# A change to a kernel

A Trainium2 kernel in raw Bass. Each change is traced through the code before it is run; then its result is given, and at the end why.

## The inputs

From the reference program:

~~~python
D_MODEL = 1024
BATCH = 1
SEQ = 256
DEPTH = 1
PLE_DIM = 256
EPS = 1e-6
SSD_HEADS = 16
SSD_HEAD_DIM = 64
SSD_INNER = SSD_HEADS * SSD_HEAD_DIM
SSD_GROUPS = 2
SSD_STATE = 64
SSD_CONV = 4
SSD_CHUNK = 128
SSD_CONV_CH = SSD_INNER + 2 * SSD_GROUPS * SSD_STATE
ATT_HEADS = 16
ATT_HEAD_DIM = 64
ATT_INNER = ATT_HEADS * ATT_HEAD_DIM
MOBA_BLOCK = 256
MOBA_TOPK = 3
MOBA_QCHUNK = 16
ROPE_THETA = 10000.0
IN_SPLITS = (SSD_INNER, SSD_CONV_CH, SSD_HEADS, ATT_INNER, ATT_INNER, ATT_INNER, D_MODEL, D_MODEL)
IN_WIDTH = 7440
N_GROUPS = 4
EXPERTS_PER_GROUP = 8
TOPK_IN_GROUP = 2
D_EXPERT = 256
HY_WIDTH = 512
HY_ORDER = 2
SHORT_CONV = 3
FILTER_EMB = 33
FILTER_HIDDEN = 64
DECAY_TARGET = 1e-2
FAST_DECAY = 0.3
SLOW_DECAY = 1.5
MIN_DECAY = math.log(DECAY_TARGET) / SLOW_DECAY
MAX_DECAY = math.log(DECAY_TARGET) / FAST_DECAY
MLA_HEADS = 8
QK_NOPE = 64
QK_ROPE = 32
QK_DIM = QK_NOPE + QK_ROPE
V_DIM = 64
Q_LORA = 384
KV_LORA = 256
ATTN_WIDTH = MLA_HEADS * V_DIM
def setup_inputs(seed=0):
    out = dict(first_inputs(seed))
    for name, value in second_inputs(seed + 1).items():
        if name != "x":
            out[name + "_2"] = value
    return out
def setup_inputs(seed=0):
    import zlib
    import numpy as np
    out = dict(_drawn_inputs(seed))
    spreads = {}
    factors = {'b_router_group': 8.0,
     'b_router_expert': 3.567,
     'ple_norm_w': 6.897,
     'g_norm_2': 8.0,
     'b_gate_2': 8.0,
     'b_short_2': 8.0,
     'b_f1_2': 8.0,
     'freq_1_2': 8.0,
     'b_f2_2': 8.0,
     'freq_2_2': 8.0,
     'hy_bias_2': 3.079,
     'g_cq_2': 64.0,
     'g_ckv_2': 64.0,
     'g_qn_2': 64.0,
     'g_kn_2': 64.0}
    for name, (base, spread) in spreads.items():
        noise = np.random.default_rng([zlib.crc32(name.encode()), seed]).standard_normal(out[name].shape)
        drawn = base * np.exp(spread * noise) if base else spread * noise
        out[name] = __import__('jax').numpy.asarray(drawn.astype(out[name].dtype))
    for name, factor in factors.items():
        out[name] = (out[name] * factor).astype(out[name].dtype)
    return out
~~~

## The kernel

This version passes the check below. Parts that the changes do not touch are left out, as marked.

~~~python
import math
from contextlib import ExitStack
import numpy as np
import concourse.bass as bass
from concourse import mybir
F32 = mybir.dt.float32
F32R = mybir.dt.float32r
I32 = mybir.dt.int32
U32 = mybir.dt.uint32
ALU = mybir.AluOpType
ACT = mybir.ActivationFunctionType
AX = mybir.AxisListType
L = 256
D = 1024
# ... lines 15 to 20 left out
TWO_PI = 2.0 * math.pi
PI_A = 6.28125
PI_B = float(np.float32(np.round((TWO_PI - PI_A) * 2.0 ** 20) / 2.0 ** 20))
PI_C = float(np.float32(TWO_PI - PI_A - PI_B))
PI_MAX = 3.1415925
# ... lines 26 to 32 stand in the diff
    one = {}
    one["ident"] = np.eye(128)
    one["tri"] = (p[:, None] <= p[None, :]) * 1.0
    one["mneg"] = np.where(p[None, :] >= p[:, None], 0.0, -1e30)
    causal = np.where(p[None, :] <= p[:, None], 0.0, -1e30)
    one["matt"] = np.concatenate([causal, np.zeros((128, 128)), causal], axis=1)
    one["iota"] = np.tile(np.arange(8.0), (128, 1))
    half = np.arange(32, dtype=np.float32)
    one["invf"] = np.tile(np.float32(10000.0) ** (-half / np.float32(32)), (128, 1))
    one["ones"] = np.ones((128, 4))
    one["mhalf"] = np.full((128, 4), -0.5)
    two = {}
    t = np.arange(L, dtype=np.float64)
    th = 2.0 * np.pi * (t + 0.5) / 512.0
# ... lines 47 to 59 stand in the diff
    two["decay"] = tile(np.exp(-tt * deltas)[turned])
    inv = 10000.0 ** (-np.arange(0, 32, 2) / 32.0)
    ang = t[:, None] * inv[None, :]
    two["cos2"] = tile(np.cos(ang))
    two["sin2"] = tile(np.sin(ang))
    f = np.linspace(1e-4, 15.0, 16)
    an = (2.0 * np.pi / L) * t[:, None] * f[None, :]
    z = np.concatenate([tt, np.cos(an), -np.sin(an)], axis=-1)
    zt = np.zeros((128, 256))
    zt[:33] = z[turned].T
    two["zT"] = zt
    three = np.concatenate([np.tile(np.arange(64.0), (128, 1)), np.tile(np.eye(64), (2, 1))], axis=1)
    cat = lambda spec, d: np.concatenate([d[n] for n, _ in spec], axis=1).astype(np.float32)
    return cat(CONSTS, one), cat(CONSTS1, one), cat(CONSTS2, two), three.astype(np.float32)
# ... lines 74 to 79 left out
class Queue:
    def __init__(self, sem):
        self.sem, self.n, self.ops, self.seen = sem, 0, [], {}
    def do(self, fn, *after, inc=1):
        need = {}
        flat = list(after)
        while flat:
# ... lines 87 to 89 left out
            elif t is not None:
# ... lines 91 to 104 left out
        self.do(fn, after, inc=0)
    def emit(self, eng):
        for waits, fn, inc in self.ops:
            for s, v in waits:
                eng.wait_ge(s, v)
            if fn is None:
# ... lines 111 to 114 left out
def program(nc, A, out):
    ctx = ExitStack()
    with ctx:
        sem = lambda name: ctx.enter_context(nc.semaphore(name))
        sb = lambda name, shape, dt=F32: ctx.enter_context(nc.sbuf_tensor(name, shape, dt))
        PE, AC, DV, PO = (Queue(sem(n)) for n in ("s_pe", "s_act", "s_dve", "s_pool"))
# ... lines 121 to 124 left out
        with ExitStack() as other:
            WHf, WLf, HDhf, HDlf, arena_r, cv_r, sg_r, XN_r = (
                other.enter_context(nc.sbuf_tensor(n + "o", shape, F32 if dt is F32R else F32R))
                for n, shape, dt in shared)
        WH, WL, HDh, HDl, arena, cv_, sg_, XN = (sb(n, shape, dt) for n, shape, dt in shared)
        HD_, HDf = (HDh, HDl), (HDhf, HDlf)
        raw = sb("raw", [128, NRAW, SLOT])
        HT = tuple(sb(n, [128, 8, L], F32R) for n in ("HTh", "HTl"))
        rt_ = sb("rt_", [128, 2048])
        PV = cv_[:, 512:1024]
        X = sb("X", [128, 2, D])
        c1 = sb("c1", [128, sum(n for _, n in CONSTS + CONSTS1)])
        C = {}
# ... lines 138 to 161 left out
        def bank():
            i = bset[0][bpos[0] % len(bset[0])]
            bpos[0] += 1
            return take(i)
        def dma(q, dst, src, s, *after):
# ... lines 167 to 169 left out
            else:
                q.do(lambda e: e.dma_start(dst, src).then_inc(s, 16), *after, inc=0)
        groups = {}
        def load(group, dst, src, *after, q=None):
            if group not in groups:
                groups[group] = [sem("d_" + group), 0]
# ... lines 176 to 217 left out
        def fetch():
            while fetched[0] < len(plan):
                d = plan[fetched[0]]
                if d["before"] is not None and d["before"] not in drained:
# ... lines 222 to 230 left out
        def ahead():
            while len(split) < len(order):
                d = plan[order[len(split)]]
                if d["reads"] is not None and d["reads"] >= len(freed):
                    break
                if any(j is not None and j not in drained for j in d["direct"]):
                    break
                room = [freed[d["reads"]] if d["reads"] is not None else None]
                room += [drained[j] for j in d["direct"] if j is not None]
                c, n = d["c"], d["n"]
                hi, lo = (x[:, d["slot"], 0:c * n] for x in (WH, WL))
                rv = raws[d["buf"]][:, 0:c * n]
                th = AC.do(lambda e, hi=hi, rv=rv: e.activation(hi, rv, ACT.Copy), d["arrived"], room)
                tl = DV.do(lambda e, hi=hi, lo=lo, rv=rv: e.tensor_tensor(lo, rv, hi.bitcast(F32), ALU.subtract), th,
                           room)
                drained[order[len(split)]] = tl
                split.append([tuple(x.rearrange("p (c n) -> p c n", c=c) for x in (hi, lo)), tl])
                fetch()
# ... lines 249 to 255 left out
        def wtiles(w, kc, c0, c1_):
            per = min(kc, SLOT // (c1_ - c0))
            tiles = []
            for a in range(0, kc, per):
                b = min(kc, a + per)
                pair, tok = wslot(w, c0, a)
                tiles += [(tuple(x[:, j, :] for x in pair), tok, j == b - a - 1) for j in range(b - a)]
            return tiles
# ... lines 264 to 267 left out
        for t_ in range(2):
# ... lines 269 to 286 left out
        def mm(out_, lhsT, rhs, start, stop, *after, inc=0):
            return PE.do(lambda e: e.matmul(out_, lhsT, rhs, start=start, stop=stop, skip_group_check=True),
                         *after, inc=inc)
# ... lines 290 to 298 left out
        def tt(out_, a, b, op, *after):
            return DV.do(lambda e: e.tensor_tensor(out_, a, b, op), *after)
# ... lines 301 to 313 left out
        def gemm(lhs, tiles, n, after, n0=0):
            kc = len(tiles)
            bk = [bank() for _ in range(2)]
            for c, (w, wt, last) in enumerate(tiles):
                for t in range(2):
                    l = tuple(x[:, c, t * 128:t * 128 + 128] for x in lhs)
                    tok = mm3(bk[t][1][:, 0:n], l, tuple(x[:, n0:n0 + n] for x in w), c == 0, c == kc - 1,
                              wt, at(after, c), bk[t][2] if c == 0 else None, inc=last and t == 1)
                if last:
                    done_with(tok)
            return bk, tok
        fills = []
        def products(lhs, weight, n, after, then, turned=False):
            w, kc, c0, c1_ = weight
# ... lines 328 to 346 left out
        def step(n):
            while n and fills:
                if next(fills[0], 0) == 0:
                    fills.pop(0)
                else:
                    n -= 1
# ... lines 353 to 359 left out
        def channels(w, c0, width, after):
            per = SLOT // width
            bk = [bank() for _ in range(0, width, 128)]
            toks = [None] * len(bk)
# ... lines 364 to 380 left out
        def free(b, *toks):
            bfree[b[0]] = list(toks)
        st = [sm(8) for _ in range(2)]
        stn = [0]
        def rms_scale(parts, width, *after, junk, prev=None):
            stn[0] ^= 1
            ss = st[stn[0]][:, 0:len(parts)]
            toks = []
# ... lines 389 to 400 left out
        def transposed(dst, src, kc, w, *after, dfree=None, turned=False):
            toks = Each()
            for c0 in range(0, kc, 2):
                b = bank()
                m = min(2, kc - c0)
                for c in range(c0, c0 + m):
                    for t in range(2):
                        o_ = (c - c0) * 256
# ... lines 409 to 426 left out
        def rms_rows(src, *after, nfree=None):
            sc, t = rms_scale([src[:, 0, :], src[:, 1, :]], D, *after, nfree, junk=[XN[:, 0, :], XN[:, 1, :]])
            return [act(XN[:, 0, :], src[:, 0, :], ACT.Copy, t, scale=sc[:, 0:1]),
                    ts(XN[:, 1, :], src[:, 1, :], sc[:, 1:2], None, ALU.mult, None, t)]
# ... lines 431 to 444 left out
        w_in, wso, wao, wo, w2, wpl, wpg, wuq, wukv, whn, wa2, wo2 = (m2(n) for n in (
# ... lines 446 to 448 left out
        def halves(w, kc, c0=0, n=512, m=2):
# ... lines 450 to 453 left out
        for c0 in (2320, 3344, 2832, 3856, 4368, 4880, 0, 512):
            halves(w_in, 8, c0, m=1)
        halves(w_in, 8, 5392, m=4)
        for w in (wao, wso, wo):
            halves(w, 8)
        for e_ in range(33):
# ... lines 460 to 480 left out
        for t_ in range(2):
# ... lines 482 to 501 left out
        for i, n in enumerate(("b_f1_2", "freq_1_2", "b_f2_2", "freq_2_2")):
            load("late", rows2[i:i + 1, :], A[n])
        t_n = rms_rows(X, loaded("x"))
        t_h = rows_T(anw, t_n, loaded("anw"))
        ahead()
        b = bank()
# ... lines 508 to 518 left out
        ta = [ts(ang[:, i, :], C["invf"], posf[:, i:i + 1], None, ALU.mult, None, t, loaded("c1")) for i in range(2)]
# ... lines 520 to 525 left out
        Q = arena[:, o:o + 2048].rearrange("p (t d) -> p t d", t=2); o += 2048
# ... lines 527 to 538 left out
        O = Q
        conv = cv_[:, :].rearrange("p (j l) -> p j l", j=4)
        cfree = [None] * 4
        t_xbc = [None] * 10
        dt_bk = None
        for q0, q1 in ((1024, 1536), (1536, 2048), (2048, 2320)):
            got = channels(w_in, q0, q1 - q0, t_h)
            ahead()
            for j, (b, tok) in list(enumerate(got))[::-1 if len(got) == 3 else 1]:
                g = (q0 - 1024) // 128 + j
                if g == 10:
                    dtT = sg_[0:16, 0:256]
                    t_dtT = act(dtT, b[1][0:16, 0:256], ACT.Copy, tok)
                    free(b, t_dtT)
                    continue
                u, cv = b[1][:, 0:256], conv[:, g % 4, :]
                k = act(cv, u, ACT.Identity, tok, cfree[g % 4], t_col, scale=cw[:, 3, g:g + 1], bias=cb[:, g:g + 1])
                for s in (1, 2, 3):
                    k = stt(cv[:, s:L], u[:, 0:L - s], cw[:, 3 - s, g:g + 1], cv[:, s:L], ALU.mult, ALU.add, k)
                free(b, k)
                cfree[g % 4] = t_xbc[g] = act(XBC[:, g, :], cv, ACT.Silu, k)
        rtmp = rt_[:, :].rearrange("p (j l) -> p j l", j=4)
        rfree = [None] * 2
        t_q = []
        t_k = []
        def project_rope(c0, dst, col, toks, dfree=None):
            tiles = wtiles(w_in, 8, c0, c0 + 512)
            bk, tok = gemm(HT, tiles, 512, t_h)
            ahead()
            for t_ in range(2):
                ps = bk[t_][1][:, :].rearrange("p (h d) -> p h d", d=64)
                x1, x2 = ps[:, :, 0:32], ps[:, :, 32:64]
                co = cosv[:, t_, :].unsqueeze(1).to_broadcast([128, 8, 32])
                si = sinv[:, t_, :].unsqueeze(1).to_broadcast([128, 8, 32])
                ov = dst[:, t_, col:col + 512].rearrange("p (h d) -> p h d", d=64)
                rt = [rtmp[:, 2 * t_ + i // 2, (i % 2) * 256:(i % 2) * 256 + 256].rearrange("p (h d) -> p h d", d=32)
                      for i in range(4)]
                f_ = rfree[t_]
                a = tt(rt[0], x1, co, ALU.mult, tok, t_cos, f_)
                b_ = tt(rt[1], x2, si, ALU.mult, tok, t_sin, f_)
                c_ = tt(rt[2], x2, co, ALU.mult, tok, t_cos, f_)
                d_ = tt(rt[3], x1, si, ALU.mult, tok, t_sin, f_)
                free(bk[t_], d_)
                e_ = tt(ov[:, :, 0:32], rt[0], rt[1], ALU.subtract, a, b_, dfree)
                g_ = tt(ov[:, :, 32:64], rt[2], rt[3], ALU.add, c_, d_, dfree)
                rfree[t_] = g_
                toks += [e_, g_]
        def project(w, c0, dst, col, f, toks, lhs, kc, after, *more, n=512):
            tiles = wtiles(w, kc, c0, c0 + n)
            bk, tok = gemm(lhs, tiles, n, after)
            ahead()
            for t_ in range(2):
                if f is None:
                    k = copy(dst[:, t_, col:col + n], bk[t_][1][:, 0:n], tok, *more)
                else:
                    k = act(dst[:, t_, col:col + n], bk[t_][1][:, 0:n], f, tok, *more)
                free(bk[t_], k)
                toks.append(k)
        project_rope(2320 + 0, Q, 0, t_q)
        project_rope(3344 + 0, K, 0, t_k)
        dt_b = bank()
        for t_ in range(2):
            t_dtraw = tp(dt_b[1][:, t_ * 16:t_ * 16 + 16], dtT[:, t_ * 128:t_ * 128 + 128], t_dtT, dt_b[2],
                         inc=(t_ == 1))
        dt, e1, u1, m1, dA = sm(2, 16), sm(2, 16), sm(2, 16), sm(2, 16), sm(2, 16)
        dbc = dtb.unsqueeze(1).to_broadcast([128, 2, 16])
        k = tt(dt, dt_b[1][:, 0:32].rearrange("p (t h) -> p t h", t=2), dbc, ALU.add, t_dtraw)
        free(dt_b, k)
        m = ts(m1, dt, 0.0, None, ALU.max, None, k)
        k2 = stt(e1, m1, -2.0, dt, ALU.mult, ALU.add, k, m)
        k2 = act(e1, e1, ACT.Exp, k2)
        t_ea = act(alog, alog, ACT.Exp, loaded("early"))
        k3 = ts(u1, e1, 1.0, None, ALU.add, None, k2)
        k4 = act(dt, u1, ACT.Ln, k3, m, k2)
        d1, r1 = sm(2, 16), sm(2, 16)
        k5 = ts(d1, u1, 1.0, None, ALU.subtract, None, k3)
        k5 = tt(d1, e1, d1, ALU.subtract, k5)
# ... lines 616 to 620 left out
        project_rope(2320 + 512, Q, 512, t_q)
        project_rope(3344 + 512, K, 512, t_k)
        t_xs = []
        for t_ in range(2):
            for j0 in (0, 4):
                b = bank()
# ... lines 627 to 633 left out
        b = bank()
        tok = tp(b[1][:, 0:128], XBC[:, 8, 0:128], t_xbc[8], b[2], inc=1)
# ... lines 636 to 638 left out
        b = bank()
        for t_ in range(2):
            mm(b[1][:, t_ * 16:t_ * 16 + 16], C["tri"], dA[:, t_, :], True, True, t_dA, b[2], loaded("c1"))
        tok = mm(b[1][:, 32:48], C["ones"][:, 0:1].to_broadcast([128, 128]), dA[:, 0, :], True, True, inc=1)
        t_ac = DV.do(lambda e, b=b: e.tensor_copy(Ac, b[1][:, 0:32].rearrange("p (t h) -> p t h", t=2)), tok)
        k = tt(dec, b[1][:, 32:48], Ac[:, 0, :], ALU.subtract, tok, t_ac)
# ... lines 645 to 649 left out
        t_xd = [tt(hd(XD[:, t_, :]), hd(XS[:, t_, :]), hb(dt[:, t_, :]), ALU.mult, t_xs, t_dt, t_h) for t_ in range(2)]
        t_xe = tt(hd(XE[:, :]), hd(XD[:, 0, :]), hb(dec), ALU.mult, t_xd[0], t_dec)
        t_v = []
        for i in range(2):
            project(w_in, 4368 + 512 * i, V, 512 * i, None, t_v, HT, 8, t_h)
        CB = cv_[:, 0:512].rearrange("p (i l) -> p i l", i=4)
        t_cb = []
        for g in range(2):
            b = bank()
            for t_ in range(2):
                tok = mm(b[1][:, t_ * 128:t_ * 128 + 128], XBC[g * 64:g * 64 + 64, 8, t_ * 128:t_ * 128 + 128],
# ... lines 661 to 665 left out
        for g in range(2):
            b = bank()
            tok = mm(b[1][:, :], BN, XE[:, g * 512:g * 512 + 512], True, True, t_bn, t_xe, b[2], inc=1)
# ... lines 669 to 672 left out
        def heads_T(dst, src, after, toks):
            for j0 in range(0, 8, 2):
                b = bank()
                for j in (j0, j0 + 1):
                    for t_ in range(2):
                        o_ = (j - j0) * 256 + t_ * 128
# ... lines 679 to 738 left out
        for h in range(19):
            if h < 16:
                scores(h)
            step(1)
# ... lines 743 to 746 left out
        step(99)
# ... lines 748 to 751 left out
        for i in range(4):
            fill_project(w_in, 5392 + 512 * i, (GS, GA)[i // 2], 512 * (i % 2), ACT.Sigmoid, t_g, HT, 8, t_h, t_att, t_o)
        bset[0], fset[0] = list(range(6)), [6, 7]
        for t_ in range(2):
            sub = []
            for h0 in range(0, 16, 4):
                b = bank()
                for h in range(h0, h0 + 4):
                    lh = dA[:, t_, h:h + 1].to_broadcast([128, 128])
                    tok = mm(b[1][:, (h - h0) * 128:(h - h0) * 128 + 128], lh, C["tri"], True, True, t_dA, b[2],
                             inc=(h == h0 + 3))
                ks = [stt(LM[:, h, :], b[1][:, (h - h0) * 128:(h - h0) * 128 + 128], Ac[:, t_, h:h + 1], C["mneg"],
                          ALU.subtract, ALU.add, tok, t_ac, lfree) for h in range(h0, h0 + 4)]
                free(b, ks[-1])
                step(3)
                sub.append(act(LM[:, h0:h0 + 4, :], LM[:, h0:h0 + 4, :], ACT.Exp, ks[-1]))
            for g in range(2):
# ... lines 769 to 771 left out
                b = bank()
                step(2)
                for h in range(8 * g, 8 * g + 8):
                    tok = mm(b[1][:, (h - 8 * g) * 64:(h - 8 * g) * 64 + 64], LM[:, h, :],
# ... lines 776 to 782 left out
                if t_ == 1:
                    b = bank()
                    tok = mm(b[1][:, :], XBC[g * 64:g * 64 + 64, 9, 128:256], PV[g * 64:g * 64 + 64, :], True, True,
# ... lines 786 to 793 left out
        step(99)
# ... lines 795 to 797 left out
        t_oT = transposed(HT, lambda t_: O[:, t_, :], 8, None, t_o, dfree=t_g)
        parts = [Y[:, t_, g * 512:g * 512 + 512] for t_ in range(2) for g in range(2)]
        junk = [XN[:, t_, g * 512:g * 512 + 512] for t_ in range(2) for g in range(2)]
        sc, t = rms_scale(parts, 512, t_y, t_h, junk=junk)
        t_yn = [ts(junk[i], parts[i], sc[:, i:i + 1], None, ALU.mult, None, t) for i in range(4)]
        YT = tuple(arena_r[:, o:o + 2048].rearrange("p (c l) -> p c l", c=8) for o in (6656, 12800))
        for i in range(2):
            bk, tok = gemm(HT, wtiles(wao, 8, 512 * i, 512 * i + 512), 512, t_oT)
# ... lines 806 to 810 left out
            ahead()
            if i == 0:
                t_yT = transposed(YT, lambda t_: XN[:, t_, :], 8, snw, t_yn, loaded("late"), dfree=[t_y, t_o])
        for i in range(2):
            bk, tok = gemm(YT, wtiles(wso, 8, 512 * i, 512 * i + 512), 512, t_yT)
            for t_ in range(2):
                cs = slice(512 * i, 512 * i + 512)
                k = tt(GS[:, t_, cs], bk[t_][1][:, :], GS[:, t_, cs], ALU.mult, tok, t_g)
                free(bk[t_], k)
                t_mg.append(tt(MG[:, t_, cs], MG[:, t_, cs], GS[:, t_, cs], ALU.add, k, t_mg[2 * i + t_]))
            ahead()
        t_mT = transposed(HT, lambda t_: MG[:, t_, :], 8, None, t_mg, dfree=[(PE.sem, PE.n)])
        t_x = []
        def residual(bk, tok, i):
            for t_ in range(2):
                cs = slice(512 * i, 512 * i + 512)
                k = tt(X[:, t_, cs], bk[t_][1][:, :], X[:, t_, cs], ALU.add, tok)
                free(bk[t_], k)
                t_x.append(k)
        for i in range(2):
            bk, tok = gemm(HT, wtiles(wo, 8, 512 * i, 512 * i + 512), 512, t_mT)
            residual(bk, tok, i)
            ahead()
        t_n = rms_rows(X, t_x, nfree=t_yT)
        t_h = rows_T(mnw, t_n, loaded("late"), hfree=[(PE.sem, PE.n)])
        t_b1 = [t_x, t_mg, t_y, t_qt, t_kt, t_mT]
# ... lines 837 to 841 left out
        t_xh = act(XNh[:, :, :], XN[:, :, :], ACT.Copy, t_n, t_b1)
        t_xl = tt(XNl[:, :, :], XN[:, :, :], XNh[:, :, :].bitcast(F32), ALU.subtract, t_xh, t_h)
        t_zero = DV.do(lambda e: e.memset(rt_[:, 1024:1792], 0.0), t_b1)
        b = bank()
        for c in range(8):
            tok = mm3(b[1][0:36, 0:256], tuple(x[:, c, :] for x in WR), tuple(x[:, c, :] for x in HT), c == 0, c == 7,
                      at(t_h, c), t_wr, b[2], inc=(c == 7))
        lgT = rt_[0:36, 0:256]
        k = act(lgT, b[1][0:36, 0:256], ACT.Copy, tok, t_x)
        free(b, k)
        b = bank()
        for t_ in range(2):
# ... lines 854 to 863 left out
        assert spos[0] <= mark
        spos[0] = mark
        t_comb = []
        tm = DV.do(lambda e: e.memset(g8, -3.0e38), t_h)
        def route(t_):
            k = DV.do(lambda e, t_=t_: e.tensor_copy(g8[:, t_, 0:4], lg[:, t_, 0:4]), t_lg, tm)
            yield
            k = DV.do(lambda e, t_=t_: e.max(gm[:, t_, :], g8[:, t_, :]), k)
            yield
            k1 = DV.do(lambda e, t_=t_: e.max_index(gi[:, t_, :], gm[:, t_, :], g8[:, t_, :]), k)
            yield
            k1 = DV.do(lambda e, t_=t_: e.tensor_copy(gf[:, t_, :], gi[:, t_, :]), k1)
            yield
            koh = ts(goh[:, t_, :], C["iota"][:, 0:4], gf[:, t_, 0:1], None, ALU.is_equal, None, k1)
            yield
            k = ts(ge[:, t_, :], lg[:, t_, 0:4], gm[:, t_, 0:1], None, ALU.subtract, None, k)
            yield
            k = act(ge[:, t_, :], ge[:, t_, :], ACT.Exp, k, accum_out=gs_[:, t_:t_ + 1])
            yield
            kg = DV.do(lambda e, t_=t_: e.reciprocal(gs_[:, t_:t_ + 1], gs_[:, t_:t_ + 1]), k)
            yield
# ... lines 885 to 887 left out
            yield
            k = tt(es[:, t_, 0:16], es[:, t_, 0:16], es[:, t_, 16:32], ALU.add, k)
            yield
            k = tt(e8[:, t_, :], es[:, t_, 0:8], es[:, t_, 8:16], ALU.add, k)
            yield
            k = DV.do(lambda e, t_=t_: e.max(em[:, t_, :], e8[:, t_, :]), k)
            yield
            k1 = DV.do(lambda e, t_=t_: e.max_index(ei[:, t_, :], em[:, t_, :], e8[:, t_, :]), k)
            yield
            k1 = DV.do(lambda e, t_=t_: e.tensor_copy(ef[:, t_, :], ei[:, t_, :]), k1)
            yield
            ka = ts(o1[:, t_, :], C["iota"], ef[:, t_, 0:1], None, ALU.is_equal, None, k1)
            yield
            kb = ts(o2[:, t_, :], C["iota"], ef[:, t_, 1:2], None, ALU.is_equal, None, k1)
            yield
            k = ts(w1[:, t_, 1:2], em[:, t_, 1:2], em[:, t_, 0:1], None, ALU.subtract, None, k)
# ... lines 904 to 906 left out
            k2 = ts(w1[:, t_, 0:1], w1[:, t_, 1:2], 1.0, None, ALU.add, None, k)
            yield
            k2 = DV.do(lambda e, t_=t_: e.reciprocal(w1[:, t_, 0:1], w1[:, t_, 0:1]), k2)
            yield
            k2 = tt(w1[:, t_, 1:2], w1[:, t_, 1:2], w1[:, t_, 0:1], ALU.mult, k2)
            yield
            k2 = ts(w1[:, t_, :], w1[:, t_, :], gs_[:, t_:t_ + 1], None, ALU.mult, None, k2, kg)
# ... lines 914 to 922 left out
        both = [route(0), route(1)]
# ... lines 924 to 940 left out
        tok = mm(b[1][:, 32:64], C["tri"], sel[:, 1, :], False, True, inc=1)
# ... lines 942 to 948 left out
        tok = mm(b[1][0:1, 0:1], any_, C["ones"][:, 0:1], True, True, k, b[2], inc=1)
# ... lines 950 to 953 left out
        assert sum(w for _, w in CONSTS2) <= 4416
# ... lines 955 to 958 left out
        C1 = 10752 + sum(w for _, w in CONSTS2[:6])
        load("c2", c2[:, 0:cst2.shape[1]], cst2, t_b1)
        o = 0
        KF = arena[:, 0:4096].rearrange("p (t d) -> p t d", t=2)
# ... lines 963 to 978 left out
        SG = sg_[:, :].rearrange("p (a l) -> p a l", a=2)
# ... lines 980 to 1005 left out
        def slots(q):
# ... lines 1007 to 1022 left out
            for p0 in (0, 64):
                o_, i_ = cs[p0:p0 + 64, 2 * q:2 * q + 2], b[1][p0:p0 + 64, p0 // 64:p0 // 64 + 3:2]
# ... lines 1025 to 1042 left out
        def hidden(e_):
            b = bank()
            for j in range(4):
                o_ = 256 * (j // 2) + j % 2
# ... lines 1047 to 1050 left out
            o_ = 128 * (e_ % 2)
# ... lines 1052 to 1054 left out
        def down(e_):
            i = direct.pop(0)
            w, o_ = raw_view(plan[i]), 64 * (e_ % 2)
# ... lines 1058 to 1064 left out
            if e_ % 2:
                a = e_ // 2
                yfree_[:] = []
                for h in range(2):
# ... lines 1069 to 1071 left out
                    yfree_.append(stt(YL[:, sl], yb[h][1][:, :], cs[:, a:a + 1], YH[:, sl].bitcast(F32), ALU.mult,
                                      ALU.subtract, k, scattered.get(a - 1)))
                t_y2[a] = list(yfree_)
        def scatter(a):
            for t in range(2):
                for h in range(2):
                    for y in (YH, YL):
                        tok = mm(acc[2 * t + h][1][:, :], PTt[(a // 2) % 2][:, a % 2, t * 128:t * 128 + 128],
                                 y[:, 512 * h:512 * h + 512], a == 0 and y is YH, a == 15 and y is YL, t_y2[a],
                                 t_PT[a // 2], acc[2 * t + h][2] if a == 0 else None,
                                 inc=(t == 1 and h == 1 and y is YL))
            scattered[a] = tok
        def filter_columns():
            b = bank()
# ... lines 1086 to 1089 left out
        def filter_layer(wgt, src, bcol, fcol, *after):
            b = bank()
            tok = mm(b[1][0:64, 0:256], wgt, src, True, True, *after, b[2], inc=1)
# ... lines 1093 to 1096 left out
        def kernels(n):
            t_, i = n // 4, n % 4
            b = bank()
            tok = mm(b[1][:, :], FH[:, 1, t_ * 128:t_ * 128 + 128], FW[:, i * 512:i * 512 + 512], True, True, t_fh,
                     loaded("filt"), b[2], inc=1)
            kv = KF[:, t_, i * 512:i * 512 + 512]
            k = tt(kv, b[1][:, :], C["decay"][:, t_ * 512:t_ * 512 + 512], ALU.mult, tok, loaded("c2"), t_gu[27])
            free(b, k)
            if t_ == 0 and i % 2 == 0:
                k = tt(kv[0:1, :], kv[0:1, :], hyb[:, i * 256:i * 256 + 512], ALU.add, k, loaded("hyb"))
            t_kf.append(k)
        t_kf = []
        direct = [i for i, d in enumerate(plan) if d["buf"] >= NRAW]
# ... lines 1110 to 1113 left out
        acc, yb = [bank() for _ in range(4)], [bank() for _ in range(2)]
# ... lines 1115 to 1118 left out
        for e_ in range(34):
# ... lines 1120 to 1123 left out
            ahead()
# ... lines 1125 to 1134 left out
            if e_ == 7:
                t_fh = filter_columns()
            if e_ == 11:
                t_fh = filter_layer(f1[:, :], C["zT"][0:33, :], 0, 1, loaded("c2"), loaded("filt"), t_fh, t_b1)
            if e_ == 15:
# ... lines 1140 to 1148 stand in the diff
            for i in range(2):
                cs = slice(512 * i, 512 * i + 512)
                k = tt(X[:, t_, cs], acc[2 * t_ + i][1][:, :], X[:, t_, cs], ALU.add, tok)
                bfree[acc[2 * t_ + i][0]] = [k]
                t_x.append(k)
# ... lines 1154 to 1157 left out
        t_moe = [(PE.sem, PE.n), (DV.sem, DV.n), (AC.sem, AC.n)]
        main = PE, AC, DV
        PE, AC, DV = (Queue(sem(n)) for n in ("s_pe2", "s_act2", "s_dve2"))
# ... lines 1161 to 1163 left out
        HTf = [x[:, :, :].bitcast(F32) for x in HT]
        pe_, dv_ = None, None
        for e_ in range(32):
            for j, w in enumerate((wg, wu)):
                load("fb", FGU[:, :, 256 * j:256 * j + 256], w[e_].rearrange("(p c) n -> p c n", c=8), pe_, t_moe, q=AC)
            load("fb", FD, wd[e_].rearrange("(p c) n -> p c n", c=2), pe_, t_moe, q=AC)
            for j in range(2):
                for f in range(2):
                    for c in range(8):
                        for p_ in range(2):
                            o_ = 256 * j + f
                            tok = mm(banks[j][:, 256 * f:256 * f + 256], FGU[:, c, o_:o_ + 255:2], HTf[p_][:, c, :],
                                     c == 0 and p_ == 0, c == 7 and p_ == 1, loaded("fb"), t_moe, dv_,
                                     inc=(f == 1 and c == 7 and p_ == 1))
            k = act(FSU, banks[0][:, :].rearrange("p (f l) -> p f l", f=2), ACT.Silu, tok, dv_, t_moe)
            k = tt(FHID, FSU, banks[1][:, :].rearrange("p (f l) -> p f l", f=2), ALU.mult, k, pe_, t_moe)
            for t in range(2):
                for h in range(2):
                    for c in range(2):
                        pe_ = mm(banks[2 + 2 * t + h][:, :], FHID[:, c, t * 128:t * 128 + 128],
                                 FD[:, c, 512 * h:512 * h + 512], c == 0, c == 1, k, inc=(t == 1 and h == 1 and c == 1))
            for t in range(2):
                for h in range(2):
                    xv = X[:, t, 512 * h:512 * h + 512]
                    dv_ = stt(xv, banks[2 + 2 * t + h][:, :], over[:, t, e_:e_ + 1], xv, ALU.mult, ALU.add, pe_, dv_)
        section = PE, AC, DV
        PE, AC, DV = main
# ... lines 1191 to 1193 left out
            q.branch(flag[0:1, :], t_flag, more)
        t_ks = []
        def spectra():
            for dst, m0, m1_ in ((KR, "fc", "fc1"), (KI, "fs", "fs1")):
                for o_ in range(2):
# ... lines 1199 to 1207 stand in the diff
        def mirrored(d0, d1, bk, odd, *after):
            k = act(d0, bk[0][1][:, :], ACT.Copy, *after)
            free(bk[0], k)
            if odd:
                k = tt(d1, bk[1][1][:, :], d0, ALU.subtract, k, *after)
            else:
                k = tt(d1, d0, bk[1][1][:, :], ALU.subtract, k, *after)
            k = tt(d0, d0, bk[1][1][:, :], ALU.add, k)
            free(bk[1], k)
            return k
# ... lines 1218 to 1231 stand in the diff
            for t_ in range(2):
                cs = slice(512 * i, 512 * i + 512)
                sv = SG[:, t_, :]
                k = act(sv, bk[t_][1][:, :], ACT.Sigmoid, tok, t_x)
                free(bk[t_], k)
                k = tt(sv, sv, PX[:, t_, cs], ALU.mult, k, t_px)
                t_x.append(tt(X[:, t_, cs], X[:, t_, cs], sv, ALU.add, k, t_h))
            ahead()
        sc, t = rms_scale([X[:, 0, :], X[:, 1, :]], D, t_x, t_h, junk=[XN[:, 0, :], XN[:, 1, :]])
        t_x = [stt(X[:, t_, :], X[:, t_, :], sc[:, t_:t_ + 1], fw, ALU.mult, ALU.mult, t, loaded("fw"))
               for t_ in range(2)]
        t_n = rms_rows(X, t_x, nfree=[t, t_h])
        step(99)
        t_h = rows_T(gnw, t_n, loaded("late"), hfree=[(PE.sem, PE.n)])
        U = arena[:, 0:3072].rearrange("p (t i d) -> p t i d", t=2, i=3)
        t_free2 = [t_x, t_ks]
        CQ = arena[:, 16704:17472].rearrange("p (t d) -> p t d", t=2)
        CK = arena[:, 17472:18048].rearrange("p (t d) -> p t d", t=2)
        ZH = arena[:, 3072:4096].rearrange("p (t d) -> p t d", t=2)
        t_zh, t_cq, t_ck, t_za = [], [], [], []
        bset[0], fset[0] = list(range(6)), [6, 7]
        fill_project(w2, 2048, CQ, 0, ACT.Copy, t_cq, HT, 8, t_h, t_free2, n=384)
        fill_project(w2, 2432, CK, 0, ACT.Copy, t_ck, HT, 8, t_h, t_free2, n=288)
        fill_project(w2, 1536, ZH, 0, ACT.Silu, t_zh, HT, 8, t_h, t_free2, turned=True)
        tiles_at = [conv[:, g, :] for g in range(4)] + [XN[:, g // 4, (g % 4) * 256:(g % 4) * 256 + 256] for g in range(8)]
        t_u, t_tr = [[], [], []], []
        def conv_T(i):
            for t_ in range(2):
                b = bank()
# ... lines 1261 to 1268 left out
        for i in range(3):
            for j, (b, tok) in enumerate(channels(w2, 512 * i, 512, t_h)):
                g = 4 * i + j
                u, cv = b[1][:, 0:256], tiles_at[g]
                k = act(cv, u, ACT.Identity, tok, t_moe, t_h, scale=w3[:, 1, g:g + 1], bias=b3[:, g:g + 1])
# ... lines 1274 to 1277 left out
            ahead()
            step(8 if i < 2 else 5)
# ... lines 1280 to 1289 left out
        OT2 = tuple(x[:, 0:4, :] for x in HT)
        G1 = arena[:, C1:C1 + 2048].rearrange("p (t d) -> p t d", t=2)
# ... lines 1292 to 1295 left out
        for t_ in range(2):
            load("bg", G1[:, t_, :], bgr[0:D].partition_broadcast(128), t_free2, t_kf, q=AC)
        t_g1 = []
        def fill_gate(i):
# ... lines 1300 to 1306 left out
            fills.append(products(HT, (w2, 8, 3232 + 512 * i, 3744 + 512 * i), 512, t_h, then))
        parts = [CQ[:, 0, :], CQ[:, 1, :]]
        jk = [sg_[:, 0:384], sg_[:, 384:768]]
        sc, t = rms_scale(parts, 384, t_cq, t_h, junk=jk)
# ... lines 1311 to 1313 left out
        sc, t = rms_scale(parts, 256, t_ck, t_h, junk=jk2, prev=k0)
        k1 = [ts(parts[i], parts[i], sc[:, i:i + 1], None, ALU.mult, None, t) for i in range(2)]
        conv_T(2)
        step(99)
        t_cqT = transposed(CQT, lambda t_: CQ[:, t_, :], 3, gcq, k0, loaded("late"), dfree=t_px)
        t_ckT = transposed(CKT, lambda t_: CK[:, t_, 0:256], 2, gckv, k1, loaded("late"), dfree=t_px)
# ... lines 1320 to 1324 left out
        for i in range(2):
            bk, tok = gemm(CKT, wtiles(wukv, 2, 512 * i, 512 * i + 512), 512, t_ckT)
# ... lines 1327 to 1334 left out
            ahead()
        for t_ in range(2):
# ... lines 1337 to 1346 left out
        def head_scale(src, toks, hs):
            sv = src.rearrange("p t (h d) -> p (t h) d", d=96)
            sqv = sq.rearrange("p t (h d) -> p (t h) d", d=96)
            hsv = hs.rearrange("p t h -> p (t h)")
            k = act(sqv, sv, ACT.Square, toks, t_kk, t_ckT, t_cqT, sqfree[0])
            k = DV.do(lambda e: e.tensor_reduce(hsv, sqv, AX.X, ALU.add), k)
# ... lines 1353 to 1355 left out
        def head_norm(src, gn, hs, k):
            sv = src.rearrange("p t (h d) -> p (t h) d", d=96)
# ... lines 1358 to 1361 left out
        def head_turn(src, k):
            for t_ in range(2):
                r = h8(src[:, t_, :], 96)
                x1, x2 = r[:, :, 64:80], r[:, :, 80:96]
                co = C["cos2"][:, t_ * 16:t_ * 16 + 16].unsqueeze(1).to_broadcast([128, 8, 16])
                si = C["sin2"][:, t_ * 16:t_ * 16 + 16].unsqueeze(1).to_broadcast([128, 8, 16])
                rv = [t16[i][:, t_, :, :] for i in range(4)]
                a = tt(rv[0], x1, co, ALU.mult, k, t_qk, t_tr)
                b_ = tt(rv[1], x2, si, ALU.mult, k, t_qk)
                c_ = tt(rv[2], x1, si, ALU.mult, k, t_qk)
                d_ = tt(rv[3], x2, co, ALU.mult, k, t_qk)
                e_ = tt(x1, rv[0], rv[1], ALU.subtract, a, b_, c_, d_)
                t_qk.extend([e_, tt(x2, rv[2], rv[3], ALU.add, e_)])
        t_hq, t_hk = head_scale(KQ, t_kq, hs8[0]), head_scale(KK, t_kk, hs8[1])
        YR = XN[:, 0, :].rearrange("p (f d) -> p f d", f=2)
        YI = XN[:, 1, :].rearrange("p (f d) -> p f d", f=2)
        src, t_src = (lambda t_: U[:, t_, 0, :]), t_u[0]
        yfree = [(DV.sem, DV.n), (AC.sem, AC.n), (PE.sem, PE.n)]
# ... lines 1380 to 1409 stand in the diff
            else:
                head_turn(KQ, t_hq)
                step(3)
                head_turn(KK, t_hk)
# ... lines 1414 to 1422 stand in the diff
                if o_ == 1:
                    k = tt(uv, uv, ZH[:, t_, :], ALU.mult, k, t_zh)
                t_src.append(k)
            yfree = [(PE.sem, PE.n)]
            step(4 if o_ == 0 else 2)
            src = (lambda t_, o_=o_: U[:, t_, 1 + o_, :])
        t_uz = t_src
        for t_ in range(2):
            load("bg2", G2[:, t_, :], bgr[D:2 * D].partition_broadcast(128), t_uz, q=AC)
        t_uT = transposed(UT, lambda t_: U[:, t_, 2, :], 4, None, t_uz, dfree=[t_kq, t_kk, t_v2], turned=True)
        step(99)
# ... lines 1434 to 1455 left out
        def heads_T(h):
            s, b = h % 2, bank()
            for i, sr in enumerate((KQ, KK)):
# ... lines 1459 to 1464 left out
        def scores2(h):
            s, b = h % 2, bank()
            for t_ in range(2):
                tok = mm(b[1][:, t_ * 256:t_ * 256 + 256], QH[:, s, t_ * 128:t_ * 128 + 128], KH[:, s, :], True, True,
# ... lines 1469 to 1472 left out
            r = DV.do(lambda e: e.tensor_reduce(m_, ps, AX.X, ALU.max), tok, t_ex.get(h - 4))
# ... lines 1474 to 1478 left out
        def weights2_T(h):
            s, b = h % 4, bank()
# ... lines 1481 to 1485 left out
        def values2(h):
            s = h % 4
            for t_ in range(2):
                for kk in range(2):
                    tok = mm(obk[t_][1][:, h * 64:h * 64 + 64], P_T[s][:, t_ * 256 + kk * 128:t_ * 256 + kk * 128 + 128],
# ... lines 1491 to 1494 left out
        for h in range(11):
            if h < 8:
                heads_T(h)
            step(1)
            if 1 <= h <= 8:
                scores2(h - 1)
            step(1)
            if 2 <= h <= 9:
                weights2_T(h - 2)
            if h >= 3:
                tok = values2(h - 3)
        step(99)
        for t_ in range(2):
            rs = rsum[:, t_, 0:8]
            k = DV.do(lambda e, rs=rs, t_=t_: e.reciprocal(rs, ssum[:, t_, 0:8]), t_ex[7])
            k = tt(hd(O2[:, t_, :]), hd(obk[t_][1][:, :]), rs.unsqueeze(2).to_broadcast([128, 8, 64]), ALU.mult, k, tok)
            bfree[obk[t_][0]] = [k]
            t_o2.append(tt(O2[:, t_, :], O2[:, t_, :], ZA[:, t_, :], ALU.mult, k, t_za))
        bset[0] = list(range(8))
        bpos[0] = 0
        t_oT = transposed(OT2, lambda t_: O2[:, t_, :], 4, None, t_o2, dfree=[(PE.sem, PE.n)])
        for i in range(2):
            bk, tok = gemm(OT2, wtiles(wa2, 4, 512 * i, 512 * i + 512), 512, t_oT)
            for t_ in range(2):
                cs = slice(512 * i, 512 * i + 512)
                k = tt(G2[:, t_, cs], bk[t_][1][:, :], G2[:, t_, cs], ALU.mult, tok, t_g1)
                free(bk[t_], k)
                t_m2[2 * i + t_] = tt(G1[:, t_, cs], G1[:, t_, cs], G2[:, t_, cs], ALU.add, k, t_m2[2 * i + t_])
            ahead()
        t_mT = transposed(HT, lambda t_: G1[:, t_, :], 8, None, t_m2, dfree=[(PE.sem, PE.n)])
        t_x = []
        s_out = sem("s_out")
        outr = out.rearrange("a (t p) d -> p (a t) d", p=128)
        for i in range(2):
            bk, tok = gemm(HT, wtiles(wo2, 8, 512 * i, 512 * i + 512), 512, t_mT)
            residual(bk, tok, i)
            cs = slice(512 * i, 512 * i + 512)
            dma(None, outr[:, :, cs], X[:, :, cs], s_out, list(t_x))
            ahead()
        block = ctx.enter_context(nc.Block())
        @block.sync
        def _(e):
            seen = {}
            for after, fn, s in sp_ops:
                flat = list(after)
                while flat:
# ... lines 1541 to 1543 left out
                    elif t is not None and seen.get(t[0], 0) < t[1]:
# ... lines 1545 to 1560 left out
_INS = ["x", "p", "positions", "attn_norm_w", "w_in", "conv_w", "conv_b", "dt_bias", "a_log", "d_skip", "ssd_norm_w",
# ... lines 1562 to 1566 left out
def kernel(**inputs):
# ... lines 1568 to 1573 left out
    for name, a in [(n, inputs[n]) for n in _INS] + consts:
        a = np.ascontiguousarray(a)
# ... lines 1576 to 1581 left out
~~~

## The check

Each version is built for the chip and then run in the instruction-level simulator with its race detector on. The run must end, and the outputs must be finite and agree with the reference within bounds. A version can fail by a data race, a semaphore race, a deadlock, NaN or inf, wrong values, a read of memory that it has not written, or a refusal by the build. The simulator fills memory that was never written with NaN and refuses most reads of bytes that still belong to an earlier tile.

## Change 1, to the kernel above

~~~diff
--- before.py
+++ after.py
@@ -26,7 +26,7 @@
 CONSTS = [("ident", 128)]
 CONSTS1 = [("tri", 128), ("mneg", 128), ("matt", 384), ("iota", 8), ("invf", 32), ("ones", 4),
           ("mhalf", 4)]
-CONSTS2 = [("fc", 256), ("fs", 256), ("ic", 256), ("is_", 256), ("cos2", 32), ("sin2", 32), ("fc1", 256), ("fs1", 256),
+CONSTS2 = [("fc", 512), ("fs", 512), ("ic", 512), ("is_", 512), ("cos2", 32), ("sin2", 32), ("fc1", 256), ("fs1", 256),
            ("decay", 1024), ("zT", 256)]
 def constants():
     p = np.arange(128)
@@ -47,13 +47,13 @@
     def tile(m):
         return m.reshape(2, 128, -1).transpose(1, 0, 2).reshape(128, -1)
     turned = np.concatenate([np.arange(0, L, 2), np.arange(1, L, 2)])
-    te, th = t[turned], th[:128]
+    te, th = t[turned], np.concatenate([th[:128], th[:127:-1]])
     two["fc"] = tile(np.cos(te[:, None] * th[None, :]))
     two["fs"] = tile(-np.sin(te[:, None] * th[None, :]))
-    two["fc1"] = tile(np.cos((te[:, None] + 1) * th[None, :]))
-    two["fs1"] = tile(np.sin((te[:, None] + 1) * th[None, :]))
-    two["ic"] = np.cos(th[:, None] * te[None, :]) / 256.0
-    two["is_"] = -np.sin(th[:, None] * te[None, :]) / 256.0
+    two["fc1"] = tile(np.cos((te[:, None] + 1) * th[None, :128]))
+    two["fs1"] = tile(np.sin((te[:, None] + 1) * th[None, :128]))
+    two["ic"] = tile(np.cos(th[:, None] * te[None, :]) / 256.0)
+    two["is_"] = tile(-np.sin(th[:, None] * te[None, :]) / 256.0)
     tt = np.linspace(0.0, 1.0, L)[:, None]
     lo, hi = math.log(1e-2) / 1.5, math.log(1e-2) / 0.3
     deltas = np.abs(np.linspace(lo, hi, 512))
@@ -1140,9 +1140,9 @@
                 t_fh = filter_layer(f2[:, :], FH[:, 1, :], 2, 3, t_fh)
             if e_ == 27:
                 load("hyb", hyb, A["hy_bias_2"].rearrange("a o n -> a (o n)"), t_gu[27], q=AC)
-            if e_ >= 32:
-                for n in range(4):
-                    kernels(4 * (e_ - 32) + n)
+            if e_ >= 28:
+                for n in ((0, 1), (2, 3), (4,), (5,), (6,), (7,))[e_ - 28]:
+                    kernels(n)
         tok = scattered[15]
         t_x = []
         for t_ in range(2):
@@ -1199,9 +1199,11 @@
                     bk = [bank(), bank()]
                     for i, b in enumerate(bk):
                         for mat, half, t_ in ((m0, 0, i), (m1_, 1, 1 - i)):
-                            tok = mm(b[1][:, :], C[mat][:, t_ * 128:t_ * 128 + 128],
-                                     KF[:, t_, (2 * o_ + half) * 512:(2 * o_ + half) * 512 + 512], half == 0, half == 1,
-                                     t_kf, b[2], inc=(half == 1))
+                            m = C[mat][:, t_ * 128 * (2 - half):t_ * 128 * (2 - half) + 128]
+                            tok = mm(b[1][:, :], m, KF[:, t_, (2 * o_ + half) * 512:(2 * o_ + half) * 512 + 512],
+                                     half == 0, half == 1, t_kf, b[2], inc=(half == 1))
+                        if i == 0:
+                            yield
                     t_ks.append(mirrored(dst[:, 0, o_ * 512:o_ * 512 + 512], dst[:, 1, o_ * 512:o_ * 512 + 512], bk,
                                          dst is KI, tok, t_moe))
                     yield
@@ -1218,14 +1220,14 @@
         fills.append(spectra())
         t_pT = transposed(PT_, lambda t_: PN[:, t_, :], 2, None, loaded("filt"), dfree=t_moe)
         t_px = []
-        step(1)
+        step(0)
         for i in range(2):
             project(wpl, 512 * i, PX, 512 * i, None, t_px, PT_, 2, t_pT,
                     t_moe)
         t_n = rms_rows(X, t_x, nfree=t_moe)
-        step(2)
+        step(3)
         t_h = rows_T(pnw, t_n, loaded("late"), hfree=t_moe)
-        step(1)
+        step(0)
         t_x = []
         for i in range(2):
             bk, tok = gemm(HT, wtiles(wpg, 8, 512 * i, 512 * i + 512), 512, t_h)
@@ -1380,30 +1382,29 @@
         fill_project(w2, 2720, ZA, 0, ACT.Silu, t_za, HT, 8, t_h, t_free2)
         fill_gate(0)
         fill_gate(1)
-        UF = [SG[:, 0, :], SG[:, 1, :], arena[:, 13888:14400], arena[:, 14400:14912]]
-        assert C1 + 2048 <= 13888
         for o_ in range(2):
-            t_uf = []
-            for i, mat in enumerate(("fc", "fs")):
-                bk = [bank(), bank()]
-                for t_ in range(2):
-                    tok = mm(bk[t_][1][:, :], C[mat][:, t_ * 128:t_ * 128 + 128], src(t_), True, True, t_src,
-                             bk[t_][2], inc=1)
-                t_uf.append(mirrored(UF[2 * i], UF[2 * i + 1], bk, i == 1, tok, yfree))
+            t_yf = []
             for f in range(2):
+                ub = []
+                for mat in ("fc", "fs"):
+                    b = bank()
+                    for t_ in range(2):
+                        tok = mm(b[1][:, :], C[mat][:, t_ * 256 + f * 128:t_ * 256 + f * 128 + 128], src(t_), t_ == 0,
+                                 t_ == 1, t_src, b[2], inc=(t_ == 1))
+                    ub.append((b, tok))
+                (br, tr), (bi, ti) = ub
                 kr, ki = KR[:, f, o_ * 512:o_ * 512 + 512], KI[:, f, o_ * 512:o_ * 512 + 512]
-                ur, ui = UF[f], UF[2 + f]
-                a = tt(YR[:, f, :], ur, kr, ALU.mult, t_uf, t_ks, yfree)
-                c_ = tt(YI[:, f, :], ur, ki, ALU.mult, t_uf)
-                k = tt(ur, ui, ki, ALU.mult, a, c_)
-                k1 = tt(YR[:, f, :], YR[:, f, :], ur, ALU.subtract, k)
-                k = tt(ui, ui, kr, ALU.mult, k)
-                k2 = tt(YI[:, f, :], YI[:, f, :], ui, ALU.add, k)
-            k = tt(UF[0], YR[:, 0, :], YR[:, 1, :], ALU.add, k1, k2)
-            t_ye = tt(UF[1], YI[:, 0, :], YI[:, 1, :], ALU.subtract, k)
-            k = tt(YR[:, 1, :], YR[:, 0, :], YR[:, 1, :], ALU.subtract, k)
-            t_yo = tt(YI[:, 1, :], YI[:, 0, :], YI[:, 1, :], ALU.add, k, t_ye)
-            folded = ((UF[0], UF[1], t_ye), (YR[:, 1, :], YI[:, 1, :], t_yo))
+                T0, T1 = SG[:, 0, :], SG[:, 1, :]
+                a = tt(YR[:, f, :], br[1][:, :], kr, ALU.mult, tr, t_ks, yfree)
+                b_ = tt(T0, bi[1][:, :], ki, ALU.mult, ti, yfree)
+                k1 = tt(YR[:, f, :], YR[:, f, :], T0, ALU.subtract, a, b_)
+                c_ = tt(YI[:, f, :], br[1][:, :], ki, ALU.mult, tr)
+                d_ = tt(T1, bi[1][:, :], kr, ALU.mult, ti, yfree)
+                k2 = tt(YI[:, f, :], YI[:, f, :], T1, ALU.add, c_, d_)
+                free(br, c_)
+                free(bi, d_)
+                yfree = [k1, k2]
+                t_yf += [k1, k2]
             step(9 if o_ == 0 else 4)
             if o_ == 0:
                 t_hq, t_hk = head_norm(KQ, gqn, hs8[0], t_hq), head_norm(KK, gkn, hs8[1], t_hk)
@@ -1414,9 +1415,12 @@
             t_src = []
             for t_ in range(2):
                 b = bank()
-                for i, mat in enumerate(("ic", "is_")):
-                    tok = mm(b[1][:, :], C[mat][:, t_ * 128:t_ * 128 + 128], folded[t_][i], i == 0, i == 1,
-                             folded[t_][2], b[2], inc=(i == 1))
+                n = 0
+                for mat, yy in (("ic", YR), ("is_", YI)):
+                    for f in range(2):
+                        tok = mm(b[1][:, :], C[mat][:, f * 256 + t_ * 128:f * 256 + t_ * 128 + 128], yy[:, f, :],
+                                 n == 0, n == 3, t_yf, b[2], inc=(n == 3))
+                        n += 1
                 uv = U[:, t_, 1 + o_, :]
                 k = tt(uv, b[1][:, :], uv, ALU.mult, tok, t_u[1 + o_])
                 free(b, k)
~~~

### Trace

1. The diff, hunk by hunk.
- Hunk 1: `CONSTS2` widths of `fc`, `fs`, `ic`, `is_` go from 256 to 512; touches `c2`, `C1` and the assert on the sum.
- Hunk 2: `th` becomes 256 long (first 128, then 255 down to 128); `fc1`, `fs1` keep `th[:128]`; `ic`, `is_` are tiled.
- Hunk 3: `kernels(n)` calls are spread over `e_` = 28..33; touches `KF`, `hyb`, `t_gu[27]`, banks.
- Hunk 4: `spectra` reads `fc`/`fs` with stride 256 and gains a `yield` between its two banks.
- Hunk 5: `step` counts 1, 2, 1 become 0, 3, 0.
- Hunk 6: `UF` and `mirrored` leave the data transform; `YR`, `YI`, `T0`, `T1` in `SG`, two banks per `f`, `yfree`, `t_yf`.
- Hunk 7: the inverse takes four accumulating matmuls on `YR`, `YI`.

2. Constant sizes. The new sum is 4×512 + 32 + 32 + 256 + 256 + 1024 + 256 = 3904, inside `<= 4416`. Shapes: `tile` of a [256, 256] array gives 512 columns, of [256, 128] gives 256, matching the spec. `C1 = 10752 + sum(CONSTS2[:6])` moves from 11840 to 10752 + 2112 = 12864. `G1` then spans 12864..14912. Does the dropped assert `C1 + 2048 <= 13888` matter? It guarded `UF` at 13888..14912, and `UF` is removed, so `G1` takes that space exactly. If `c2` starts at 10752, it ends at 14656, within 10752 + 4416 = 15168; `CQ` starts at 16704. The definition of `c2` and the users of 14912..16704 are left out. `G1` covers `fc1` onward, and its load waits `t_free2, t_kf`, where `t_free2` holds `t_ks`.

3. Hunk 3 by hand. The loop runs `e_` to 33, so `e_ - 28` is 0..5, six entries, and `n` = 0..7 each appear once, in order. At `e_` = 28, `kernels(0)` needs `t_gu[27]` and `loaded("hyb")`; the load is traced at `e_ == 27`, one trip earlier, and already indexes `t_gu[27]`. The write of `kv` into `KF` waits `t_gu[27]` on every call. Is `KF` (arena 0..4096) free after `t_gu[27]`, or did the old position at trip 32 supply the true order? The explicit token names expert 27, and the calls start on the trip after it. What occupies arena 0..4096 during the expert loop, and the bank set used there, are left out. The matmul waits `b[2]` and the bank is released by `free(b, k)` within the call.

4. Hunk 4 indices. For `half` = 0, `m` is `C["fc"][:, t_*256 : t_*256+128]`: tile `t_`, the first 128 frequencies, equal to the old `fc` tile since new `th[:128]` is the old `th`. For `half` = 1, `m` is `[t_*128 : t_*128+128]` of the 256-wide `fc1`. `mirrored` writes `dst[:, 1]` at frequency π − th_k. With th_k = 2π(k+0.5)/512, π − th_k = th_(255−k), and `th[:127:-1]` lists 255, 254, …, 128, so row k of `f` = 1 agrees with `KR[:, 1]`, `KI[:, 1]`.

5. The new `yield` leaves two banks taken, one written, while other code may call `bank()`. Each spectrum now has two yields, eight in all. `step(0)` does nothing. `step(3)`: call 1 takes a pair A and fills A0; call 2 fills A1 and runs `mirrored`, which frees both; call 3 takes pair B and fills B0, then stops. Can B0 be handed out again before its reader is traced? Between this point and `step(99)`: `rows_T(pnw, ...)` with `kc` = 8 goes, by the form of `transposed`, through `range(0, 8, 2)`, four banks; then two `gemm` calls take two banks each, four more. That is eight `bank()` calls after pair B, with no printed `step` between them that does anything: the third `step` is now `step(0)`, and the gate loop shows only `ahead()`.

6. `bank()` is round robin: `bset[0][bpos[0] % len(bset[0])]`. PSUM has 8 banks, so the set is at most 8 long. With 8, after B0 and B1 the next six calls take the other banks, and calls 7 and 8 return B0 and B1: the `gemm` with `i` = 1. With a set of 6, calls 5 and 6 return them. Either way B0 is retaken and `mm3(..., c == 0, ...)` overwrites it with the gate product before `spectra` resumes. Does `spectra` draw from a separate set? `fset` exists, but the printed `step` only calls `next` and `spectra` calls plain `bank()`; the later `bset[0], fset[0] = list(range(6)), [6, 7]` comes after `step(99)`. The body of `take(i)` is left out, so whether it refuses a bank still held is not shown. In the old code steps 1 + 2 + 1 finished all four spectra, each freeing its banks before yielding.

7. The failure followed. Pair B is `KR` with `o_` = 1. The gate's matmul into B0 follows the spectra matmuls on TensorE; the Trainium skill, "PSUM — Partial Sum Buffer", states that matmuls start and complete in program order, so that write pair is ordered. The sigmoid `act(sv, bk[t_][1]...)` reads B0 and B1. At `step(99)` the generator resumes and writes B1 waiting on `b[2]`, the token captured at the earlier take, which predates the gate's reader. Is that write ordered against the ScalarE read of B1 by the gate? Its waits are `t_kf` and the stale `b[2]`; neither follows that read. The preceding TensorE instruction is the gate's own matmul, with `rms_scale` and `rms_rows` showing no TensorE work. So with 8 banks, TensorE rewrites B1 with `start` set straight after the gate's last matmul, while ScalarE, released by `tok`, reads B0 and then B1. Nothing orders the two: a race on a PSUM bank. With 6 banks, B1 belongs to the `i` = 0 or a later use, and the stale token misses those readers likewise unless another bank wait covers them. `mirrored` then also reads gate data from B0, giving wrong `KR`.

8. Hunk 6. `yfree` guards the first writes of `YR`, `T0`, `T1`; `c_` writes `YI` after `a` on VectorE, whose wait on `yfree` has already passed. For `f` = 1, `yfree = [k1, k2]` orders the reuse of `T0`, `T1`. Each `tt` has at most one PSUM input. `free(br, c_)` and `free(bi, d_)` name the last readers. `yfree = [(PE.sem, PE.n)]` after the inverse protects `YR`, `YI` for `o_` = 1.

9. Hunk 7. `ic` tile `f` has frequencies on partitions and times in columns; `f*256 + t_*128` selects tile `f`, time block `t_`. Four matmuls accumulate, start at `n == 0`, increment at `n == 3`, all waiting `t_yf`; the sum over 256 frequencies divided by 256 equals the folded form.

10. Weighing. Constants, transforms and waits in hunks 1, 2, 4 (indices), 6 and 7 close. The fault is the generator parked on a taken bank pair across eight `bank()` calls. The unordered TensorE write into B1 against the sigmoid's read comes before the wrong values reach the output, so the forecast is a data race, with wrong values second and a refusal inside `take` possible.

Verdict before the run: it fails with a data race (chance of passing: 24 in 100).

### Result

The version failed with a data race.

~~~text
PsumBankConflict: PSUM bank conflict (core 0): Activation READ(pb0) and the earlier PE WRITE(pb0) both use PSUM bank 0, partitions 0-31, and nothing orders them: the earlier instruction is PE instruction #2868 and engine Activation is only synchronized with PE instructions through #2866.
Prior Instruction I-6116 :  PE Matmult out=[dt.float32@pb0_set:[[512, 128], [1, 512]]] in=[dt.float32@arena_set+1536:[[18944, 128], [1, 512]], dt.float32@arena_set+12864:[[18944, 128], [1, 128]]] start_tensor_calc=False stop_tensor_calc=True tile_size=(128, 128) tile_position=(0, 0)  update:S[s_pe]++1
Current Instruction I-8526 : ACT Activation wait:S[s_dve]>=693 out=[dt.float32@sg__set+512:[[1024, 128], [1, 512]]] in=[dt.float32@pb0_set:[[512, 128], [1, 512]], 0, 1, 0] func=ActivationFunctionType.Sigmoid  update:S[s_act]++1
~~~

## Trying a fix

Steps 5 and 7 found this. Operands `arena_set+12864` (`fc1`) and `+1536` identify PE #2868 as B1's second matmul for `KR`, `o_` = 1; I-8526 is the gate's sigmoid. `step(3)` parks the pair; an even count must finish it before further `bank()` calls.

~~~diff
--- before.py
+++ after.py
@@ -1226,5 +1226,5 @@
                     t_moe)
         t_n = rms_rows(X, t_x, nfree=t_moe)
-        step(3)
+        step(4)
         t_h = rows_T(pnw, t_n, loaded("late"), hfree=t_moe)
         step(0)
~~~

Four steps finish both `KR` spectra, so `mirrored` and its `free` calls precede `rows_T` and the gate. At `step(99)` both `KI` spectra take fresh pairs and finish without interruption. The expert loop ran before the reported read, which speaks for hunk 3. The remaining risk is a second fault in the new Hyena transforms or in left-out users of the arena; their printed waits and indices appear sound. Chance of passing: 87 in 100.

The patched version passed the check.

The run confirms the cause: `step(4)` ends after `mirrored` has freed the pair, so the patch cures the fault, though it was not run on a chip. No pause inside a spectrum now meets other `bank()` calls. Dropping the new `yield` would also do. With it kept, an odd count below eight would still park on a held pair. No hunk was tested alone.

## Why change 1 failed

A bank must be freed before `bank()` returns to it. The rule comes from the code: a generator keeps the token `b[2]` that it captured at the take, and no later reader's token reaches it. Before the change each `yield` of `spectra` followed `mirrored`, which frees both banks, so no step count could park it on a held pair.

A chip would be harmed: the Trainium skill, "PSUM — Partial Sum Buffer", states that two engines on one bank and quadrant at once raise an error, and that colliding reads mostly return wrong data.

The trace in hindsight. Steps 5 to 7 decided it, and they hold: the parked pair, the count of `bank()` calls, and the stale token. The message fits the eight-bank case of step 6, shows that `take` did not refuse the held bank, and places `c2` at 10752, which step 2 only assumed. The write is the second instruction after the last synchronized one, #2866, so only B1's first matmul stands between them, which fits step 7's account of TensorE work. Step 2's "exactly" is wrong: the old `UF` space, 13888..14912, is only the upper half of the new `G1`, which does not change its conclusion. Step 5's four banks for `rows_T` were inferred from `transposed`, and steps 6 and 7 rested on the unprinted `take` and bank set. Step 3 left open who uses arena 0..4096 earlier; the patched version passed with the early `kernels` calls in place, so the check found no conflict there, though the lines stay unprinted.

To carry over. When a `yield` is added to a generator that takes PSUM banks from a round-robin allocator, recount every `step(n)` to find where it stops. If it stops holding a bank, count the `bank()` calls until it resumes against the size of the bank set.
